# A change to a kernel

A Trainium2 kernel in raw Bass. Each change is traced through the code before it is run; then its result is given, and at the end why.

## The inputs

From the reference program:

~~~python
D_MODEL = 1024
BATCH = 1
SEQ = 512
DEPTH = 2
DEC_BATCH = 8
DEC_SEQ = 1
PAST_LEN = 4096
PAGE_SIZE = 128
N_BRANCH = 4
BR_WIDTH = D_MODEL // N_BRANCH
HEAD_DIM = 64
N_HEADS = BR_WIDTH // HEAD_DIM
RW_H = N_HEADS
RET_H = N_HEADS
GDN_H = N_HEADS
HG_H = N_HEADS
RW_LORA_W = D_MODEL // 16
RW_LORA_A = D_MODEL // 16
RW_LORA_G = D_MODEL // 8
RW_COLS = 3 * BR_WIDTH + RW_LORA_W + RW_LORA_A + RW_LORA_G
RW_GN_EPS = 64e-5
RET_COLS = 4 * BR_WIDTH
ROPE_BASE = 10000.0
GDN_CONV = 4
GDN_CONV_CH = 3 * BR_WIDTH
GDN_COLS = 4 * BR_WIDTH + 2 * GDN_H
HG_COLS = 4 * BR_WIDTH
GATE_COLS = N_BRANCH * D_MODEL
OFF_RET = RW_COLS
OFF_GDN = OFF_RET + RET_COLS
OFF_HG = OFF_GDN + GDN_COLS
OFF_GATE = OFF_HG + HG_COLS
IN_COLS = OFF_GATE + GATE_COLS
D_FF = ((8 * D_MODEL + 3 * 256 - 1) // (3 * 256)) * 256
CHUNK = 64
NORM_EPS = 1e-6
kernel_name = 'hybrid_rwkv7_retnet_gdn_hgrn2_step'
~~~

The reference program's inputs, by name, type and shape:

~~~text
x_prompt: float32 [1, 512, 1024]
x_sample: float32 [8, 1, 1024]
c_prompt: float32 [1, 1024]
c_sample: float32 [8, 1024]
state_rwkv: float32 [2, 8, 4, 64, 64]
state_rwkv_shift: float32 [2, 8, 1, 1024]
state_ret: float32 [2, 8, 4, 64, 64]
state_gdn: float32 [2, 8, 4, 64, 64]
state_gdn_conv: float32 [2, 8, 3, 768]
state_hgrn: float32 [2, 8, 4, 64, 64]
ada_w: float32 [2, 1024, 6144]
ada_b: float32 [2, 6144]
norm_mix_w: float32 [2, 1024]
w_in: float32 [2, 1024, 8200]
rw_mu: float32 [2, 1024]
rw_w0: float32 [2, 256]
rw_w2: float32 [2, 64, 256]
rw_a0: float32 [2, 256]
rw_a2: float32 [2, 64, 256]
rw_g2: float32 [2, 128, 256]
rw_k_k: float32 [2, 256]
rw_k_a: float32 [2, 256]
rw_r_k: float32 [2, 4, 64]
rw_ln_w: float32 [2, 256]
rw_ln_b: float32 [2, 256]
gdn_conv_w: float32 [2, 4, 768]
gdn_a_log: float32 [2, 4]
gdn_dt_bias: float32 [2, 4]
gdn_norm_w: float32 [2, 64]
hg_lb_logits: float32 [2, 256]
hg_norm_w: float32 [2, 256]
w_branch: float32 [2, 4, 256, 1024]
w_out: float32 [2, 1024, 1024]
norm_ffn_w: float32 [2, 1024]
w_gate_up: float32 [2, 1024, 5632]
w_down: float32 [2, 2816, 1024]
final_norm_w: float32 [1024]
~~~

## The kernel

This version passes the check below. Parts that the changes do not touch are left out, as marked.

~~~python
from contextlib import ExitStack
import numpy as np
import concourse.bass as bass
from concourse import mybir
F32 = mybir.dt.float32
F32R = mybir.dt.float32r
U8 = mybir.dt.uint8
ALU = mybir.AluOpType
ACT = mybir.ActivationFunctionType
AX_X = mybir.AxisListType.X
P128 = 128
D = 1024
KT = D // P128
SEQ, DEC = 512, 8
TT = SEQ + DEC
HALF = TT // 2
# ... lines 17 to 22 stand in the diff
NMOD = 1 + DEC
RING = 4
LEVELS = 7
NSLOT = 8
HG, RW, GD, RT = range(4)
PLACE = {RW: 0, RT: 1, GD: 2, HG: 3}
NEXP = -float(np.exp(-0.5))
def columns(*named):
    at, out = 0, {}
# ... lines 32 to 35 left out
PARAMS, NPARAM = columns(
# ... lines 37 to 46 left out
N_ADA_FIRST = 2 * KT
ADA_STEP = 4
N_COND = ADA_STEP * P128
QUARTER = P128 // 4
# ... lines 51 to 61 stand in the diff
def plan_layer():
    def gates(n):
# ... lines 64 to 77 left out
    plan = project(HG)
# ... lines 79 to 87 left out
def first_modulation():
    pairs = [(m, m + ADA_STEP) for m in range(0, N_ADA_FIRST, 2 * ADA_STEP)]
    return [(kind, m) for pair in pairs for kind in ("ada", "turn") for m in pair]
def wall_tiles():
    tiles = [("ada", m) for m in range(N_ADA_FIRST)]
    for kind, n, m in plan_layer():
        if kind == "ada":
            tiles += [("ada", m + j) for j in range(ADA_STEP)]
        if kind in ("proj", "gate"):
# ... lines 97 to 101 left out
class Count:
    def __init__(self):
        self.n = {}
    def next(self, sem):
        self.n[sem.num] = self.n.get(sem.num, 0) + 1
        return self.n[sem.num]
def build(nc, xt, wall, wbranch, wsmall, params, lora, cond, consts, masks, rope, rettab, logits, fnorm, shift,
          convst, states, y_out, pst_out, sst_out, shift_out, conv_out, xsave):
    plan = plan_layer()
    ctx = ExitStack()
    with ctx:
        def sb(name, shape, dt=F32):
            return ctx.enter_context(nc.sbuf_tensor(name, shape, dt))
# ... lines 115 to 119 left out
        def placed(name, at, shape, dt=F32):
# ... lines 121 to 126 left out
        PJ = placed("PJ", at_pj, [P128, 2, 8, TT])
# ... lines 128 to 135 left out
        X = sb("X", [P128, KT, TT])
        MG = X
# ... lines 138 to 142 left out
        GT = sb("GT", [P128, TT])
        CN = sb("CN", [P128, NCONST])
        MK = sb("MK", [P128, LEVELS + 1, P128], U8)
# ... lines 146 to 155 left out
        SHI = sb("SHI", [P128, 8, DEC])
        SHO = sb("SHO", [P128, 8, NMOD])
# ... lines 158 to 163 stand in the diff
        EM = sb("EM", [P128, 2, NC])
        EC = sb("EC", [P128, 2, NC])
# ... lines 166 to 170 left out
        WK = arena[:, 0:at_tok].rearrange("p (w t i) -> p w t i", w=NSLOT, t=2)
        TK = arena[:, at_tok:at_scores].rearrange("p (w c t i) -> p w c t i", w=3, c=NC, t=2)
# ... lines 173 to 179 stand in the diff
        TA = SCF[:, 0:1024].rearrange("p (b v) -> p b v", v=HD)
        TB = SCF[:, 1024:2048].rearrange("p (b v) -> p b v", v=HD)
        ROPE = WK[:, 5]
        RTB = WK[:, 7].rearrange("p t i -> p (t i)")[:, 0:N_RET]
        mx = ctx.enter_context(nc.psum_tensor("mx", [P128, 4, 512], F32))
        gm = ctx.enter_context(nc.psum_tensor("gm", [P128, 2, 2, 512], F32))
        quad = mx[:, :, 0:HALF]
        unit8 = mx[:, 0:2, :].rearrange("p e (x i) -> p (e x) i", x=4)
        unit8b = mx[:, 2:4, :].rearrange("p e (x i) -> p (e x) i", x=4)
        tok4 = [mx[:, 2 * j:2 * j + 2, :].rearrange("p t (c i) -> p t c i", c=NC) for j in range(2)]
        dec2 = [mx[:, 2 * j:2 * j + 2, :].rearrange("p k (b v) -> p (k b) v", v=HD) for j in range(2)]
        H_parts, MG_parts, AF_parts = ({"hi": a, "lo": b} for a, b in ((H_hi, H_lo), (MG_hi, MG_lo), (AF_hi, AF_lo)))
        RK, RB, AK, MT = (SC[:, k] for k in range(4))
        GAM = AK
        def cst(name):
            a, n = CONSTS[name]
            return CN[:, a:a + n]
# ... lines 197 to 205 left out
        def chunked(x):
            return x[:, :, 0:SEQ].rearrange("p t (c i) -> p t c i", c=NC)
        def units(x, n=8):
            return x.unsqueeze(1).to_broadcast([P128, n, P128])
        def matrices(x):
            return x.rearrange("p t i -> p (t i)")[:, 0:1024].rearrange("p (u i) -> p u i", u=8)
        def halves(x, lv, late):
            return x.rearrange("p u (n h i) -> p u n h i", h=2, i=1 << lv)[:, :, :, late, :]
        def packed(x, lv):
            return x.rearrange("p u (n i) -> p u n i", i=1 << lv)
        def dec(x):
            return x[:, :, SEQ:TT]
        def di(i):
# ... lines 219 to 226 stand in the diff
        def pj(n, j):
            return PJ[:, n % 2, 2 * j:2 * j + 2, :]
# ... lines 229 to 238 left out
        gemm_done, evac = s["gemm_done"], [s["evac0"], s["evac1"]]
        gate_used, gate_ready = s["gate_used"], s["gate_ready"]
        mix_done_v, mix_done_a = s["mix_done_v"], s["mix_done_a"]
        operands_v, operands_a = s["operands_v"], s["operands_a"]
        for_scalar, for_vector = s["for_scalar"], s["for_vector"]
        vector_step, scalar_step = s["vector_step"], s["scalar_step"]
        small_loaded, state_free, state_loaded = s["small_loaded"], s["state_free"], s["state_loaded"]
# ... lines 246 to 261 left out
        top, total = WK[:, 0, 0, 8:10], WK[:, 0, 0, 24:26]
        MKF = SCF[:, 0:(LEVELS + 1) * P128].rearrange("p (l i) -> p l i", l=LEVELS + 1)
        with nc.Block() as blk:
            @blk.sync
            def _(sp):
# ... lines 267 to 271 left out
            def _(dve):
                count = Count()
                def step(ins):
                    ins.then_inc(init_step, 1)
                    dve.wait_ge(init_step, count.next(init_step))
# ... lines 277 to 284 left out
                step(dve.tensor_copy(total, LE[:, 0, :]))
                for l in range(1, DEPTH):
# ... lines 287 to 292 stand in the diff
                step(dve.memset(CS[:, :], 0.0))
                step(dve.tensor_tensor(CSK, CI, CG, ALU.mult))
                step(dve.tensor_reduce(PICK[:, :], cst("ident").rearrange("p (c n) -> p n c", c=4)[:, 0:NMOD, :], AX_X, ALU.add))
            @blk.scalar
            def _(act):
# ... lines 298 to 300 left out
                act.activation(LE, LE, ACT.Exp).then_inc(init_act, 1)
        nc.all_engine_barrier()
        with nc.Fori(0, DEPTH) as layer:
# ... lines 304 to 339 left out
            consumer, at = [-1] * N_ADA_FIRST, []
            for x, (kind, n, m) in enumerate(plan):
                if kind in ("proj", "gate"):
                    at.append(x)
                if kind in ("proj", "gate", "ada"):
                    consumer += [x] * (ADA_STEP if kind == "ada" else 1)
            mixing = len(at)
# ... lines 347 to 352 stand in the diff
                if j >= 2:
                    engine.wait_ge(*last_use[splits[j - 2][0]])
            @blk.sync
            def _(sp):
# ... lines 357 to 364 left out
                def load_tile(i):
                    if i >= RING:
                        sp.wait_ge(*last_use[i - RING])
                    sp.dma_start(ring[:, i % RING], wall_l[i]).then_inc(ring_full[i % RING], 16)
# ... lines 369 to 391 left out
            def _(pool):
                zero = cst("zero").unsqueeze(2).to_broadcast([P128, 8, P128])
                pool.wait_ge(small_loaded, 80)
                pool.tensor_tensor(wsm_hi[:, :, :], wsm[:, :, :], zero[:, :, 0:64], ALU.add).then_inc(beta_split, 1)
                pool.wait_ge(beta_split, 1)
                pool.tensor_tensor(wsm_lo[:, :, :], wsm[:, :, :], wsm_hi[:, :, :].bitcast(F32), ALU.subtract
# ... lines 398 to 403 stand in the diff
                        scalar_made += 1
                        pool.wait_ge(hi_made, scalar_made)
                    else:
                        pool.tensor_tensor(hi, ring[:, i % RING], zero, ALU.add).then_inc(pool_step, 1)
# ... lines 408 to 411 left out
            def _(pe):
                count = Count()
                used = [0, 0]
                def operands(most=FILL, sem=operands_v):
                    fill(most)
                    pe.wait_ge(sem, count.next(sem))
                def ring_tile():
                    i = used[0]
                    used[0] += 1
                    pe.wait_ge(ring_full[i % RING], 16 * (i // RING + 1))
                    return ring[:, i % RING]
                def bank():
                    g = used[1]
                    used[1] += 1
                    if g >= 2:
                        pe.wait_ge(evac[g % 2], g // 2)
# ... lines 428 to 451 left out
                def gate(n, m):
# ... lines 453 to 521 left out
                def feature_sums():
# ... lines 523 to 525 left out
                    ins.then_inc(mix_done_a, 1)
# ... lines 527 to 534 left out
                def to_tokens(j, src):
                    for t in range(2):
                        for c in range(NC):
                            ins = pe.transpose(mx[:, 2 * j + t, CH * c:CH * (c + 1)], src[:, t, CH * c:CH * (c + 1)],
                                               cst("ident"))
                    return ins
                def scores(j, cp, kk, qq):
                    for t in range(2):
                        for ci in range(2):
                            for e in range(2):
                                c = slice(CH * (2 * cp + ci), CH * (2 * cp + ci + 1))
                                r = slice(HD * e, HD * (e + 1))
                                x = CH * (2 * t + ci)
# ... lines 548 to 577 stand in the diff
                    V, K, B = TK[:, 0, c], TK[:, 1, c], TK[:, 2, c]
                    Vh = V.rearrange("p t i -> p (t i)")
                    state = ((SM, SN) if n == RW else (S, SM))[c % 2]
                    operands(FILL_CHUNK)
                    if n in (RW, GD):
# ... lines 583 to 588 left out
                        ins.then_inc(mix_done_v, 1)
# ... lines 590 to 592 left out
                        ins.then_inc(mix_done_v, 1)
                        operands(FILL_CHUNK)
                    if c % 2:
                        pe.wait_ge(operands_a, count.next(operands_a))
# ... lines 597 to 602 left out
                    ins.then_inc(mix_done_v, 1)
# ... lines 604 to 616 left out
                    ins.then_inc(mix_done_a, 1)
                    if c % 2:
                        operands(FILL_SHORT, operands_a)
                def samples(n):
# ... lines 621 to 631 left out
                    ins.then_inc(mix_done_v, 1)
                    yield
                def rms_out():
                    operands()
                    head_sums(WK[:, 1]).then_inc(mix_done_a, 1)
                    yield
                    yield
                def hgrn():
# ... lines 640 to 645 left out
                    to_tokens(1, WK[:, 3]).then_inc(mix_done_v, 1)
                    yield
                    for cp in range(2):
                        for lv in range(LEVELS + 1):
                            operands()
                            if lv == 0:
                                scores(lv % 2, cp, pj(HG, 1), pj(HG, 0)).then_inc(mix_done_v, 1)
                            else:
                                scores(lv % 2, lv % 2, WK[:, 6], WK[:, 5]).then_inc(mix_done_v, 1)
# ... lines 655 to 660 left out
                def rwkv():
# ... lines 662 to 664 left out
                    for k, t in ((0, 6), (1, 6), (2, 7)):
                        operands(FILL, operands_a)
                        over_pair(lambda tt: LO[:, k, P128 * tt:P128 * (tt + 1)],
                                  lambda tt: PJ[:, 1, t, :]).then_inc(mix_done_a, 1)
                    yield
                    operands()
                    head_sums(WK[:, 4]).then_inc(mix_done_a, 1)
                    yield
                    operands()
                    head_sums(WK[:, 4]).then_inc(mix_done_v, 1)
                    yield
                    yield
                    operands()
                    to_tokens(0, pj(RW, 2))
# ... lines 679 to 685 stand in the diff
                        scores(1, cp, WK[:, 1], WK[:, 6]).then_inc(mix_done_v, 1)
                        yield
                        operands()
# ... lines 689 to 695 stand in the diff
                    yield from samples(RW)
                    operands()
                    head_sums(WK[:, 3]).then_inc(mix_done_v, 1)
                    yield
                    operands()
                    head_sums(WK[:, 0]).then_inc(mix_done_a, 1)
                    yield
                    yield
                def gdn():
                    for _ in range(6):
                        yield
                    for _ in range(2):
                        operands()
                        head_sums(WK[:, 0]).then_inc(mix_done_a, 1)
                        yield
                    operands()
                    over_pair(lambda t: CN[0:4, CONSTS["sel"][0] + P128 * t:CONSTS["sel"][0] + P128 * (t + 1)],
                              lambda t: AB[0:4, :]).then_inc(mix_done_v, 1)
                    operands()
                    over_pair(lambda t: CN[32:36, CONSTS["sel"][0] + P128 * t:CONSTS["sel"][0] + P128 * (t + 1)],
                              lambda t: AB[32:36, :]).then_inc(mix_done_v, 1)
                    yield
                    yield
                    operands()
                    to_tokens(0, WK[:, 2])
                    to_tokens(1, WK[:, 4]).then_inc(mix_done_v, 1)
# ... lines 722 to 728 stand in the diff
                            for e in range(2):
                                ins = pe.matmul(mx[:, e, 256 * t:256 * (t + 1)], cst(("row0", "row64")[e]),
                                                WK[:, 3, t, 256 * cp:256 * (cp + 1)], start=True, stop=True)
                        ins.then_inc(mix_done_v, 1)
                        yield
                        operands()
# ... lines 735 to 741 stand in the diff
                    yield from samples(GD)
                    yield from rms_out()
                def retention():
                    for j in range(2):
                        operands()
                        over_pair(lambda t: cst("rot"), lambda t: pj(RT, j)[:, t, :]).then_inc(mix_done_v, 1)
# ... lines 748 to 750 left out
                    to_tokens(1, WK[:, 3]).then_inc(mix_done_v, 1)
                    yield
                    for cp in range(2):
                        operands()
                        scores(0, cp, pj(RT, 1), pj(RT, 0)).then_inc(mix_done_v, 1)
# ... lines 756 to 777 left out
                for m in range(KT):
                    for _ in large(MG_parts, due=None if m else (lambda k: pe.wait_ge(x_ready, k + 1))):
# ... lines 780 to 803 left out
            def _(act):
                count = Count()
                g = [0]
                def step(ins, sem=scalar_step):
                    ins.then_inc(sem, 1)
                    act.wait_ge(sem, count.next(sem))
                def from_vector():
                    act.wait_ge(for_scalar, count.next(for_scalar))
                def products():
                    act.wait_ge(mix_done_a, count.next(mix_done_a))
                def rsqrt(out, src, scale, eps, sem=for_vector):
                    step(act.activation(out, src, ACT.Ln, scale=scale, bias=cst(eps)))
                    step(act.activation(out, out, ACT.Exp, scale=-0.5), sem)
# ... lines 817 to 822 left out
                def take_modulation(n, m):
                    src, done = large_done(N_COND)
                    act.activation(AD[n][m // ADA_STEP % 2], src[:, 0, :], ACT.Copy).then_inc(done, 1)
# ... lines 826 to 835 left out
                def round_weights():
# ... lines 837 to 840 left out
                    if j < len(splits):
                        wait_for_tile(act, j)
                        act.activation(w_hi[:, j % 2], ring[:, splits[j][0] % RING], ACT.Copy).then_inc(hi_made, 1)
                def load_states(n):
                    act.wait_ge(state_free, n + 1)
# ... lines 846 to 860 left out
                def take_chunk(c, out):
                    products()
# ... lines 863 to 875 stand in the diff
                    step(act.activation(q4(WK[:, 1]), q4(WK[:, 1]), ACT.Exp, scale=-0.5))
                    dst = pj(n, 3) if n == HG else WK[:, 2]
# ... lines 878 to 880 left out
                def hgrn():
                    load_states(HG)
                    x = pj(HG, 1)
                    act.wait_ge(evac[0], (g[0] + 1) // 2)
                    act.wait_ge(evac[1], g[0] // 2)
# ... lines 886 to 914 left out
                    yield from rms_out(HG)
                def rwkv():
# ... lines 917 to 922 stand in the diff
                    from_vector()
                    step(act.activation(PJ[0:64, 1, 6, :], PJ[0:64, 1, 6, :], ACT.Tanh))
# ... lines 925 to 944 left out
                    step(act.activation(WK[:, 6, :, p], WK[:, 6, :, p], ACT.Exp))
# ... lines 946 to 951 stand in the diff
                        yield from inverse()
# ... lines 953 to 963 left out
                def gdn():
# ... lines 965 to 967 left out
                    act.wait_ge(evac[0], (g[0] + 1) // 2)
                    act.wait_ge(evac[1], g[0] // 2)
# ... lines 970 to 992 left out
                    step(act.activation(WK[:, 5, :, p], WK[:, 3, :, p], ACT.Exp))
# ... lines 994 to 1000 stand in the diff
                        yield
# ... lines 1002 to 1031 left out
                for x, (kind, n, m) in enumerate(plan):
# ... lines 1033 to 1038 left out
                    elif kind == "proj":
                        src, done = large_done()
                        act.activation(h2(PJ[:, n % 2, m, :]), src, ACT.Copy).then_inc(done, 1)
                    elif kind == "beta":
                        src, done = large_done()
                        act.activation(h2(AB[:, :]), src[0:64], ACT.Copy).then_inc(done, 1)
# ... lines 1045 to 1073 left out
                for f in range(FT):
                    src, _ = large_done()
# ... lines 1076 to 1089 left out
            def _(dve):
                count = Count()
                g = [0]
                tt, ts, stt = dve.tensor_tensor, dve.tensor_scalar, dve.scalar_tensor_tensor
                MUL, ADD, SUB = ALU.mult, ALU.add, ALU.subtract
                p = slice(0, SEQ)
                def step(ins, sem=vector_step):
                    ins.then_inc(sem, 1)
                    dve.wait_ge(sem, count.next(sem))
                def issue(ins, sem=vector_step):
                    ins.then_inc(sem, 1)
                    count.next(sem)
                def from_scalar():
                    dve.wait_ge(for_vector, count.next(for_vector))
                def products():
                    dve.wait_ge(mix_done_v, count.next(mix_done_v))
# ... lines 1106 to 1109 left out
                def taken(ins, sem):
                    ins.then_inc(sem, 1)
                    dve.wait_ge(sem, (g[0] + 1) // 2)
                def projected(n):
                    dve.wait_ge(evac[0], (g[0] + 1) // 2)
                    dve.wait_ge(evac[1], g[0] // 2)
# ... lines 1116 to 1142 left out
                def to_end(out, src):
                    x = chunked(src)
# ... lines 1145 to 1177 stand in the diff
                            step(ts((SM, SN)[c % 2][:, t, :], S[:, t, :], EM[:, t, c:c + 1], None, MUL),
                                 (vector_step, operands_v)[t])
# ... lines 1180 to 1197 left out
                    sem = operands_v if c == 1 or (c == 0 and n != RW) or (c == 2 and n != RW) else vector_step
                    issue(stt(then[:, 0, :], now[:, 0, :], CD[:, 0, c:c + 1], ST[:, 0, :], MUL, ADD))
                    step(stt(then[:, 1, :], now[:, 1, :], CD[:, 1, c:c + 1], ST[:, 1, :], MUL, ADD),
                         sem)
# ... lines 1202 to 1307 left out
                def rwkv():
# ... lines 1309 to 1357 left out
                    step(tt(WK[:, 0, :, p], WK[:, 0, :, p], WK[:, 3, :, p], MUL), operands_v)
                    products()
# ... lines 1360 to 1367 stand in the diff
                        step(tt(RB, unit8b, units(cst("incl")), MUL), operands_v)
# ... lines 1369 to 1375 stand in the diff
                            chunk(RW, 2 * cp + ci)
                            yield
# ... lines 1378 to 1393 left out
                def gdn():
# ... lines 1395 to 1445 left out
                    take_tokens(0, 0)
                    take_tokens(2, 1, operands_v)
# ... lines 1448 to 1455 stand in the diff
                            for t in range(2):
# ... lines 1457 to 1463 left out
                        step(tt(GAM, GAM, units(cst("incl")), MUL), operands_v)
# ... lines 1465 to 1471 stand in the diff
                            chunk(GD, 2 * cp + ci)
# ... lines 1473 to 1517 left out
                def split_sum(m):
                    from_scalar()
                    step(tt(MG_lo[:, m, :], MG[:, m, :], MG_hi[:, m, :].bitcast(F32), SUB), x_ready)
# ... lines 1521 to 1526 left out
                def add_square(k, sem=vector_step):
                    step(tt(H[:, 0, :], H[:, 0, :], H[:, k, :], ADD), sem)
# ... lines 1529 to 1547 left out
                for kind, n, m in plan:
# ... lines 1549 to 1554 left out
                    else:
                        g[0] += 1
                        dve.wait_ge(evac[(g[0] - 1) % 2], (g[0] + 1) // 2)
                        src, done = large_done()
                        if n == HG:
                            dve.wait_ge(x_saved, 16)
                            taken(tt(h2(MG[:, m, :]), src, h2(GT[:, :]), MUL), done)
# ... lines 1562 to 1570 stand in the diff
                    residual(m, 2 * KT)
                    if m:
# ... lines 1573 to 1578 left out
                def split_inner(f, sem):
                    from_scalar()
                    step(tt(AF_lo[:, f, :], AT[:, f % 2, :], AF_hi[:, f, :].bitcast(F32), SUB), sem)
# ... lines 1582 to 1594 left out
        with nc.Block() as blk:
            @blk.vector
            def _(dve):
# ... lines 1598 to 1610 left out
            def _(pe):
# ... lines 1612 to 1617 left out
            def _(act):
# ... lines 1619 to 1625 left out
            def _(sp):
# ... lines 1627 to 1667 left out
    for lv in range(LEVELS):
# ... lines 1669 to 1684 left out
def kernel(**inputs):
# ... lines 1686 to 1708 left out
    for i, (kind, m) in enumerate(wall_tiles()):
# ... lines 1710 to 1720 left out
    def put(name, x):
        at, n = PARAMS[name]
# ... lines 1723 to 1749 left out
        args.append(nc.dram_tensor(name, x.shape, mybir.dt.from_np(x.dtype), kind="ExternalInput").ap())
# ... lines 1751 to 1753 left out
        args.append(nc.dram_tensor(name, shape, F32, kind="ExternalOutput").ap())
# ... lines 1755 to 1766 left out
~~~

## The check

Each version is built for the chip and then run in the instruction-level simulator with its race detector on. The run must end, and the outputs must be finite and agree with the reference within bounds. A version can fail by a data race, a semaphore race, a deadlock, NaN or inf, wrong values, a read of memory that it has not written, or a refusal by the build. The simulator fills memory that was never written with NaN and refuses most reads of bytes that still belong to an earlier tile. The race detector takes semaphore waits and drains, with what follows from them, as order. Queue order serves between TensorE's matmuls and transposes, except in the row-tile case below; on another engine it does not order a compute instruction's write after an earlier compute instruction's read, whatever the distance. It also counts as data races, when nothing orders them, two engines on one PSUM bank and 32-partition quadrant, reads included; two matmuls from different row tiles of one tiling mode into one bank and quadrant; and two Pool instructions in which different Q7 cores both read or both write the same 16 partitions, the cores being counted from each operand's start partition. A wait on an engine's compute instruction covers its earlier compute instructions. Most reads of SBUF or PSUM bytes last written under another tensor's name are refused, padding included.

## Change 1, to the kernel above

~~~diff
--- before.py
+++ after.py
@@ -17,6 +17,8 @@
 DEPTH = 2
 HD = 64
 CH = 128
+BLK = 32
+SBLK = BLK // 2
 NC = SEQ // CH
 D_FF = 2816
 FT = D_FF // P128
@@ -51,11 +53,12 @@
 FILL, FILL_SHORT, FILL_CHUNK = 30, 0, 8
 PARTS = (("lo", "hi"), ("hi", "lo"), ("hi", "hi"))
 PARTS_BESIDE = {HG: 4, RW: 2, GD: 0, RT: 2}
-BEFORE = {HG: [12, 8, 8, 8, 8], RW: [7, 11, 7, 12, 10, 10, 8, 8],
-          GD: [4, 4, 4, 4, 4, 6, 4, 4, 10, 8, 8, 4],
+DIAGONAL = 5
+BEFORE = {HG: [12, 8, 8, 8, 8], RW: [7, 11, 7, 12, 10, 10, 8, 8] + [5] * DIAGONAL,
+          GD: [4, 4, 4, 4, 4, 6, 4, 4, 10, 8, 8, 4] + [5] * DIAGONAL,
           RT: [8, 4, 8]}
-PAIR = {HG: [4] * (LEVELS + 1) + [4, 4], RW: [3, 3] + [1] * LEVELS + [4, 4],
-        GD: [4, 4] + [1] * LEVELS + [4, 4], RT: [3, 3, 3]}
+PAIR = {HG: [4] * (LEVELS + 1) + [4, 4], RW: [3, 3, 3, 3, 4, 4],
+        GD: [4, 4, 3, 3, 4, 4], RT: [3, 3, 3]}
 AFTER = {HG: [8, 4, 4, 4], RW: [8, 4, 4, 4, 4], GD: [8, 4, 4, 4], RT: [8, 4, 4, 4]}
 IDLE = {n: BEFORE[n] + 2 * PAIR[n] + AFTER[n] for n in range(4)}
 STAGES = {n: len(x) for n, x in IDLE.items()}
@@ -158,6 +161,7 @@
         CVI = sb("CVI", [P128, 6, 3, DEC])
         CVO = sb("CVO", [P128, 6, 3, NMOD])
         mark = sb("mark", [4, 1])
+        HALVES = sb("HALVES", [P128, 2])
         NA = sb("NA", [4, 1])
         GC = sb("GC", [P128, 2, NC, 2])
         CD = sb("CD", [P128, 2, NC])
@@ -173,7 +177,8 @@
         SCF = arena[:, at_scores:at_scores + 4096]
         SC = SCF.rearrange("p (k u i) -> p k u i", k=4, u=8)
         GRF = arena[:, at_scores + 4096:at_scores + 6144]
-        M = GRF[:, 0:1024].rearrange("p (u i) -> p u i", u=8)
+        TOP = GRF[:, 0:512].rearrange("p (u i) -> p u i", u=8)
+        PRODUCT = GRF[:, 512:1024].rearrange("p (u i) -> p u i", u=8)
         LT = GRF[:, 1024:2048].rearrange("p (u i) -> p u i", u=8)
         SD = GRF[:, 0:1024].rearrange("p (b v) -> p b v", v=HD)
         RHS, U, ST = GRF[:, 1024:1280], GRF[:, 1280:1536], GRF[:, 1536:1792].rearrange("p (t i) -> p t i", t=2)
@@ -219,8 +224,11 @@
             return DI[:, i, :].rearrange("p (t b) -> p t b", t=2)
         def dib(i):
             return DI[:, i, :].unsqueeze(2).to_broadcast([P128, 16, HD])
-        W = matrices(WK[:, 7])
-        L_LEVEL = {RW: (matrices(WK[:, 5]), matrices(PJ[:, 1, 6:8, :])), GD: (matrices(WK[:, 4]), matrices(WK[:, 2]))}
+        INV, INVT = (WK[:, 7].rearrange("p t i -> p (t i)")[:, a:a + 512].rearrange("p (u i) -> p u i", i=BLK)
+                     for a in (0, 512))
+        COLUMNS = {n: WK[:, w].rearrange("p t i -> p (t i)") for n, w in ((RW, 5), (GD, 4))}
+        DECAY = WK[:, 2].rearrange("p t i -> p (t i)")[:, 0:512].rearrange("p (u i) -> p u i", i=BLK)
+        ROWS, COLS = SCF[:, 0:1024], SCF[:, 1024:2048]
         AD = {n: [room[:, j, 0:N_COND] for j in range(2)] for n, room in
               ((HG, WK[:, 7]), (RW, PJ[:, 1, 0:2]), (GD, PJ[:, 0, 4:6]), (RT, WK[:, 4]))}
         i64b = cst("i64").unsqueeze(1).to_broadcast([P128, 16, HD])
@@ -287,6 +295,9 @@
                     step(dve.tensor_tensor(total, total, LE[:, l, :], ALU.add))
                 step(dve.reciprocal(total, total))
                 step(dve.memset(LB[:, 0, :], 0.0))
+                step(dve.tensor_reduce(WK[:, 3, 0, 0:8].rearrange("p (h q) -> p q h", h=2),
+                                       cst("ident").rearrange("p (q h x) -> p q h x", h=2, x=SBLK), AX_X, ALU.add))
+                step(dve.tensor_reduce(HALVES[:, :], WK[:, 3, 0, 0:8].rearrange("p (h q) -> p h q", h=2), AX_X, ALU.add))
                 for l in range(1, DEPTH):
                     step(dve.tensor_tensor(LE[:, l, :], LE[:, l, :], total, ALU.mult))
                     step(dve.tensor_tensor(LB[:, l, :], LB[:, l - 1, :], LE[:, l, :], ALU.add))
@@ -347,6 +358,11 @@
             on_scalar = {j for j, (i, _) in enumerate(splits)
                          if j >= mixing + 2 or (j >= 2 and consumer[i - RING] <= at[j - 2])}
             rounds_after = {at[j - 2]: j in on_scalar for j in range(2, mixing + 2)}
+            products, pool_sums = len(first_modulation()), {}
+            for x, (kind, n, m) in enumerate(plan):
+                products += 2 if kind == "gate" else kind != "mix"
+                if kind == "gate" and n in (RW, GD):
+                    pool_sums[at.index(x)] = (m, products)
             def wait_for_tile(engine, j):
                 i = splits[j][0]
                 engine.wait_ge(ring_full[i % RING], 16 * (i // RING + 1))
@@ -398,6 +414,11 @@
                                    ).then_inc(beta_split, 1)
                 scalar_made = 0
                 for j, (i, _) in enumerate(splits):
+                    for jx in range(max(0, j - 2), j):
+                        if jx in pool_sums and (jx == j - 2 or i - RING < len(consumer) and consumer[i - RING] > at[jx]):
+                            m, product = pool_sums.pop(jx)
+                            pool.wait_ge(evac[(product - 1) % 2], (product + 1) // 2)
+                            pool.tensor_tensor(MG[:, m, :], MG[:, m, :], GT[:, :], ALU.add).then_inc(gate_used, 1)
                     wait_for_tile(pool, j)
                     hi = w_hi[:, j % 2]
                     if j in on_scalar:
@@ -548,30 +569,46 @@
                                 ins = pe.matmul(mx[:, 2 * j + e, x:x + CH], kk[r, t, c], qq[r, t, c],
                                                 start=True, stop=True)
                     return ins
-                def inverse(n):
-                    operands()
+                def diagonal_scores(bank, kk, qq):
+                    for t in range(2):
+                        for c in range(NC):
+                            for b in range(CH // BLK):
+                                for e in range(2):
+                                    s = slice(CH * c + BLK * b, CH * c + BLK * (b + 1))
+                                    r = slice(HD * e, HD * (e + 1))
+                                    x = BLK * ((2 * e + t) * NC + c)
+                                    ins = pe.matmul(mx[BLK * b:BLK * (b + 1), bank, x:x + BLK], kk[r, t, s], qq[r, t, s],
+                                                    start=True, stop=True)
+                    return ins
+                def inverse(cp):
+                    def blocks():
+                        for u in range(8):
+                            for a in (0, 2 * BLK):
+                                yield u, u // 2 * NC + 2 * cp + u % 2, slice(a, a + BLK), slice(a + BLK, a + 2 * BLK)
+                    operands(FILL_SHORT)
+                    for u, m, i, j in blocks():
+                        ins = pe.matmul(mx[j, 0, BLK * u:BLK * (u + 1)], LT[i, u, j], INV[i, m, :], start=True, stop=True)
+                    ins.then_inc(mix_done_a, 1)
+                    operands(FILL_SHORT, operands_a)
+                    for u, m, i, j in blocks():
+                        ins = pe.matmul(mx[i, 1, BLK * u:BLK * (u + 1)], PRODUCT[j, u, 0:BLK], INVT[j, m, :],
+                                        start=True, stop=True)
+                        if i.start == 0:
+                            ins = pe.matmul(mx[j, 2, BLK * u:BLK * (u + 1)], INVT[j, m, :], PRODUCT[j, u, 0:BLK],
+                                            start=True, stop=True)
+                    ins.then_inc(mix_done_v, 1)
+                    yield
+                    top, low = slice(0, 2 * BLK), slice(2 * BLK, 4 * BLK)
+                    operands(FILL_SHORT)
                     for u in range(8):
-                        ins = pe.transpose(mx[:, u // 4, CH * (u % 4):CH * (u % 4 + 1)], L_LEVEL[n][0][:, u, :], cst("ident"))
+                        ins = pe.matmul(mx[low, 3, HD * u:HD * (u + 1)], LT[top, u, low], TOP[top, u, :], start=True, stop=True)
+                    ins.then_inc(mix_done_a, 1)
+                    operands(FILL_SHORT, operands_a)
+                    for u in range(8):
+                        ins = pe.matmul(mx[top, 0, HD * u:HD * (u + 1)], PRODUCT[low, u, :], MT[low, u, low],
+                                        start=True, stop=True)
                     ins.then_inc(mix_done_v, 1)
                     yield
-                    for lv in range(1, LEVELS):
-                        l = L_LEVEL[n][lv % 2]
-                        for g in range(2):
-                            operands(FILL_SHORT)
-                            for u in range(4 * g, 4 * g + 4):
-                                ins = pe.matmul(mx[:, g, CH * (u % 4):CH * (u % 4 + 1)], l[:, u, :], M[:, u, :],
-                                                start=True, stop=True)
-                            ins.then_inc(mix_done_a, 1)
-                        for g in range(2):
-                            operands(FILL_SHORT, operands_a)
-                            for h, (a, b) in enumerate(((W, MT), (MT, W))[:1 if lv == LEVELS - 1 else 2]):
-                                for u in range(4 * g, 4 * g + 4):
-                                    x = 256 * h + 64 * (u % 4)
-                                    ins = pe.matmul(mx[:, 2 + g, x:x + 64].rearrange("p (n i) -> p n i", i=1 << lv),
-                                                    a[:, u, :], halves(b[:, u:u + 1, :], lv, 1 - h)[:, 0],
-                                                    start=True, stop=True)
-                            ins.then_inc(mix_done_v, 1)
-                        yield
                 def chunk(n, c, qin, ain):
                     cs = slice(CH * c, CH * (c + 1))
                     heads = [(t, e, (e * 2 + t) * 2 + c % 2, HD * (2 * t + e)) for t in range(2) for e in range(2)]
@@ -679,7 +716,10 @@
                     to_tokens(1, pj(RW, 1)).then_inc(mix_done_v, 1)
                     operands()
                     to_tokens(0, WK[:, 1]).then_inc(mix_done_v, 1)
-                    yield
+                    diagonal_scores(2, WK[:, 1], WK[:, 0]).then_inc(mix_done_v, 1)
+                    yield
+                    for _ in range(DIAGONAL):
+                        yield
                     for cp in range(2):
                         operands()
                         scores(0, cp, pj(RW, 1), WK[:, 6])
@@ -689,7 +729,7 @@
                         scores(0, cp, pj(RW, 1), WK[:, 0])
                         scores(1, cp, WK[:, 1], WK[:, 0]).then_inc(mix_done_v, 1)
                         yield
-                        yield from inverse(RW)
+                        yield from inverse(cp)
                         for ci in range(2):
                             chunk(RW, 2 * cp + ci, WK[:, 6], WK[:, 0])
                             yield
@@ -722,7 +762,16 @@
                     yield
                     operands()
                     to_tokens(0, WK[:, 3]).then_inc(mix_done_v, 1)
-                    yield
+                    for t in range(2):
+                        for e in range(2):
+                            for b in range(CH // BLK):
+                                s = slice(BLK * b, BLK * (b + 1))
+                                pe.matmul(mx[s, 2, CH * (2 * e + t):CH * (2 * e + t + 1)], cst(("row0", "row64")[e])[:, s],
+                                          chunked(WK[:, 3])[:, t, :, s], start=True, stop=True)
+                    diagonal_scores(3, pj(GD, 1), WK[:, 1]).then_inc(mix_done_v, 1)
+                    yield
+                    for _ in range(DIAGONAL):
+                        yield
                     for cp in range(2):
                         operands()
                         for t in range(2):
@@ -735,7 +784,7 @@
                         scores(0, cp, pj(GD, 1), pj(GD, 0))
                         scores(1, cp, pj(GD, 1), WK[:, 1]).then_inc(mix_done_v, 1)
                         yield
-                        yield from inverse(GD)
+                        yield from inverse(cp)
                         for ci in range(2):
                             chunk(GD, 2 * cp + ci, WK[:, 6], WK[:, 5])
                             yield
@@ -863,13 +912,17 @@
                     step(act.activation(out[:, :, CH * c:CH * (c + 1)],
                                         mx[:, 2, 0:256].rearrange("p (t i) -> p t i", t=2), ACT.Copy), operands_a)
                 def inverse():
-                    yield
-                    for _ in range(1, LEVELS):
-                        for g in range(2):
-                            products()
-                            step(act.activation(W[:, 4 * g:4 * g + 4, :], mx[:, g, :].rearrange("p (u i) -> p u i", u=4),
-                                                ACT.Copy), operands_a)
-                        yield
+                    products()
+                    for a, sem in ((BLK, scalar_step), (3 * BLK, operands_a)):
+                        r = slice(a, a + BLK)
+                        step(act.activation(PRODUCT[r, :, 0:BLK], mx[r, 0, 0:8 * BLK].rearrange("p (u i) -> p u i", u=8),
+                                            ACT.Copy), sem)
+                    yield
+                    products()
+                    r = slice(2 * BLK, 4 * BLK)
+                    step(act.activation(PRODUCT[r, :, :], mx[r, 3, :].rearrange("p (u i) -> p u i", u=8), ACT.Copy),
+                         operands_a)
+                    yield
                 def rms_out(n):
                     products()
                     step(act.activation(q4(WK[:, 1]), quad, ACT.Ln, scale=1.0 / HD, bias=cst("eps")))
@@ -917,6 +970,7 @@
                     act.wait_ge(rows_ready, 1)
                     act.dma_start(of_layer(shift_out).rearrange("l p k n -> (l p) k n"), SHO[:, :, :]
                                   ).then_inc(rows_stored, 16)
+                    step(act.activation(MT, units(cst("zero").to_broadcast([P128, P128])), ACT.Copy))
                     yield
                     yield
                     yield
@@ -946,6 +1000,8 @@
                     step(act.activation(WK[:, 0, :, p], WK[:, 0, :, p], ACT.Exp), for_vector)
                     yield
                     yield
+                    for _ in range(DIAGONAL):
+                        yield
                     for cp in range(2):
                         yield
                         yield
@@ -994,7 +1050,11 @@
                     step(act.activation(WK[:, 4, :, p], WK[:, 4, :, p], ACT.Exp), for_vector)
                     yield
                     yield
-                    yield
+                    from_vector()
+                    step(act.activation(DECAY, DECAY, ACT.Exp), for_vector)
+                    yield
+                    for _ in range(DIAGONAL):
+                        yield
                     for cp in range(2):
                         from_vector()
                         step(act.activation(GAM, GAM, ACT.Exp), for_vector)
@@ -1145,33 +1205,76 @@
                     return tt(chunked(out), x[:, :, :, CH - 1:CH].to_broadcast([P128, 2, NC, CH]), x, SUB)
                 def take_tokens(which, j, sem=vector_step):
                     step(dve.tensor_copy(TK[:, which].rearrange("p c t i -> p t c i"), tok4[j]), sem)
+                def diagonal_inverse(n, blocks, sem):
+                    def doubled(x):
+                        return x[:, 0:1056].rearrange("p (n x) -> p n x", n=2)
+                    def square(x, a, i):
+                        return x[:, 0:a * i * i].rearrange("p (n j k) -> p n j k", n=a, k=i)
+                    l = ROWS.rearrange("p (i j) -> p i j", j=BLK)
+                    cols = doubled(SCF[:, 1024:])[:, :, 0:SBLK * BLK].rearrange("p n (j k) -> p n j k", k=BLK)
+                    wide = COLUMNS[n]
+                    picked = wide[:, 0:2 * 272].rearrange("p (n x) -> p n x", n=2)[:, :, 0:256].rearrange(
+                        "p n (j k) -> p n j k", k=BLK)[:, :, :, 0:SBLK]
+                    c = wide[:, 0:512].rearrange("p (f j i) -> p f j i", f=2, i=BLK)
+                    part = wide[:, 768:1024].rearrange("p (n j k) -> p n j k", n=2, k=SBLK)
+                    issue(dve.memset(COLS, 0.0))
+                    issue(dve.memset(c[:, 1, :, 0:SBLK], 0.0))
+                    step(dve.transpose(ROWS, blocks.rearrange("p u i -> p i u").unsqueeze(2).to_broadcast(
+                        [P128, BLK, 2, 4 * NC])), sem)
+                    step(dve.memset(COLS[:, 0:1024:BLK + 1], 1.0))
+                    for i in range(1, SBLK):
+                        if i in (9, 13):
+                            yield
+                        t = square(GRF, 2, i)
+                        step(tt(t, doubled(SCF[:, BLK * i:])[:, :, 0:i].unsqueeze(2).to_broadcast([P128, 2, i, i]),
+                                cols[:, :, 0:i, 0:i], MUL))
+                        step(dve.tensor_reduce(cols[:, :, 0:i, i], t, AX_X, ADD, negate=True))
+                    for f in range(2):
+                        (issue, step)[f](ts(part[:, f], cols[:, f, SBLK // 2:, 0:SBLK], HALVES[:, 1:2], None, MUL))
+                    for f in range(2):
+                        (issue, step)[f](stt(picked[:, f], cols[:, f, 0:SBLK // 2, 0:SBLK], HALVES[:, 0:1], part[:, f], MUL, ADD))
+                    yield
+                    t = GRF.rearrange("p (i j k) -> p i j k", i=SBLK, k=SBLK)
+                    y = wide[:, 768:896].rearrange("p (j i) -> p j i", i=SBLK)
+                    step(tt(t, l[:, SBLK:, 0:SBLK].unsqueeze(2).to_broadcast([P128, SBLK, SBLK // 2, SBLK]),
+                            c[:, 0, :, 0:SBLK].unsqueeze(1).to_broadcast([P128, SBLK, SBLK // 2, SBLK]), MUL))
+                    step(dve.tensor_reduce(y.rearrange("p j i -> p i j"), t, AX_X, ADD))
+                    yield
+                    step(tt(t, cols[:, 1, :, 0:SBLK].rearrange("p k i -> p i k").unsqueeze(2).to_broadcast(
+                        [P128, SBLK, SBLK // 2, SBLK]), y.unsqueeze(1).to_broadcast([P128, SBLK, SBLK // 2, SBLK]), MUL))
+                    step(dve.tensor_reduce(c[:, 0, :, SBLK:].rearrange("p j i -> p i j"), t, AX_X, ADD, negate=True))
+                    for f in range(2):
+                        step(dve.transpose(INV[:, :, SBLK * f:SBLK * (f + 1)].rearrange("p u (h j) -> p j h u", h=2),
+                                           c[:, f]))
+                    issue(dve.memset(TOP[0:BLK, :, BLK:], 0.0))
+                    step(dve.transpose(INVT, INV))
+                    yield
                 def inverse(n, cp):
-                    l = L_LEVEL[n]
-                    step(tt(l[0], LT, units(MK[:, 0, :]), MUL), operands_v)
-                    issue(tt(MT, units(cst("ident")), l[0], SUB))
-                    step(tt(l[1], LT, units(MK[:, 1, :]), MUL))
-                    products()
-                    for g in range(2):
-                        u = slice(4 * g, 4 * g + 4)
-                        step(tt(M[:, u, :], units(cst("ident"), 4), unit8[:, u, :], SUB), operands_v)
-                    yield
-                    for lv in range(1, LEVELS):
-                        if lv < LEVELS - 1:
-                            step(tt(l[(lv + 1) % 2], LT, units(MK[:, lv + 1, :]), MUL))
-                        for g in range(2):
-                            products()
-                            u = slice(4 * g, 4 * g + 4)
-                            x, y = (packed(mx[:, 2 + g, 256 * h:256 * (h + 1)].rearrange("p (u i) -> p u i", u=4), lv)
-                                    for h in range(2))
-                            m, mt = halves(M[:, u, :], lv, 0), halves(MT[:, u, :], lv, 1)
-                            if lv < LEVELS - 1:
-                                issue(tt(mt, mt, x, SUB))
-                                step(tt(m, m, y, SUB), operands_v)
-                            else:
-                                step(tt(mt, mt, x, SUB), operands_v if n == GD and g else vector_step)
-                                if g and cp:
-                                    step(dve.memset(mark[:, :], 0.0), state_free)
-                        yield
+                    def of_pair(x, r):
+                        return x[r].rearrange("p (g c) i -> p g c i", c=NC)[:, :, 2 * cp:2 * cp + 2, :]
+                    def by_unit(x, r, i):
+                        return x[r, :, i].rearrange("p (g c) i -> p g c i", c=2)
+                    for b in range(CH // BLK):
+                        r = slice(BLK * b, BLK * (b + 1))
+                        issue(dve.tensor_copy(by_unit(MT, r, r), of_pair(INVT, r)))
+                        if b < 2:
+                            issue(dve.tensor_copy(by_unit(TOP, r, r), of_pair(INV, r)))
+                    products()
+                    for a in (0, 2 * BLK):
+                        r = slice(a, a + BLK)
+                        issue(ts(MT[r, :, a + BLK:a + 2 * BLK], mx[r, 1, 0:8 * BLK].rearrange("p (u i) -> p u i", u=8),
+                                 -1.0, None, MUL))
+                    r = slice(BLK, 2 * BLK)
+                    step(ts(TOP[r, :, 0:BLK], mx[r, 2, 0:8 * BLK].rearrange("p (u i) -> p u i", u=8), -1.0, None, MUL),
+                         operands_v)
+                    yield
+                    products()
+                    top, low = slice(0, 2 * BLK), slice(2 * BLK, 4 * BLK)
+                    step(ts(MT[top, :, low], mx[top, 0, :].rearrange("p (u i) -> p u i", u=8), -1.0, None, MUL),
+                         operands_v if n == GD else vector_step)
+                    if cp:
+                        step(dve.memset(mark[:, :], 0.0), state_free)
+                    yield
                 def chunk(n, c):
                     if n == RW:
                         for t in range(2):
@@ -1360,8 +1463,10 @@
                     take_tokens(0, 0)
                     take_tokens(1, 1, operands_v)
                     products()
-                    take_tokens(2, 0, operands_v)
-                    yield
+                    take_tokens(2, 0)
+                    yield
+                    products()
+                    yield from diagonal_inverse(RW, mx[:, 2, :].rearrange("p (u i) -> p u i", i=BLK), operands_v)
                     for cp in range(2):
                         products()
                         issue(tt(RK, unit8, units(cst("incl")), MUL))
@@ -1369,7 +1474,7 @@
                         yield
                         products()
                         issue(tt(AK, unit8, units(cst("strict")), MUL))
-                        step(dve.tensor_copy(LT, unit8b))
+                        step(dve.tensor_copy(LT, unit8b), operands_v)
                         yield
                         yield from inverse(RW, cp)
                         for ci in range(2):
@@ -1448,8 +1553,17 @@
                     yield
                     products()
                     cols = mx[:, 0:2, :].rearrange("p t (c e x) -> p t c e x", c=NC, e=2)[:, :, :, :, 0]
-                    step(dve.tensor_copy(GC[:, :, :, :], cols), operands_v)
-                    yield
+                    step(dve.tensor_copy(GC[:, :, :, :], cols))
+                    products()
+                    by_block = lambda x: x.rearrange("p (e y) i -> p e y i", e=2)
+                    rows, heads = (mx[:, j, :].rearrange("p (u i) -> p u i", i=BLK) for j in (2, 3))
+                    step(tt(by_block(DECAY), by_block(rows), GC.rearrange("p t c e -> p e (t c)").unsqueeze(3).to_broadcast(
+                        [P128, 2, 2 * NC, BLK]), SUB))
+                    step(ts(DECAY, DECAY, 0.0, None, ALU.min), for_scalar)
+                    from_scalar()
+                    step(tt(DECAY, heads, DECAY, MUL), operands_v)
+                    yield
+                    yield from diagonal_inverse(GD, DECAY, vector_step)
                     for cp in range(2):
                         products()
                         for e in range(2):
@@ -1465,7 +1579,7 @@
                         yield
                         products()
                         issue(tt(RB, unit8, GAM, MUL))
-                        step(tt(LT, unit8b, GAM, MUL))
+                        step(tt(LT, unit8b, GAM, MUL), operands_v)
                         yield
                         yield from inverse(GD, cp)
                         for ci in range(2):
@@ -1562,9 +1676,12 @@
                             step(dve.tensor_copy(NA[:, :], NA[:, :]), gate_used)
                         else:
                             taken(tt(h2(GT[:, :]), src, h2(GT[:, :]), MUL), done)
-                            step(tt(MG[:, m, :], MG[:, m, :], GT[:, :], ADD), gate_used)
-                            if n == RT and m:
-                                split_sum(m - 1)
+                            if n == RT:
+                                if m == 0:
+                                    dve.wait_ge(gate_used, 3 * KT)
+                                step(tt(MG[:, m, :], MG[:, m, :], GT[:, :], ADD), gate_used)
+                                if m:
+                                    split_sum(m - 1)
                 split_sum(KT - 1)
                 for m in range(KT):
                     dve.wait_ge(x_loaded[m // 2], 16)
~~~

### Trace

1. Hunks in order.
- Constants `BLK` = 32, `SBLK` = 16, `DIAGONAL` = 5; `BEFORE` and `PAIR` get new stage counts.
- New tile `HALVES`; `M` gives way to `TOP` (GRF 0:512) and `PRODUCT` (GRF 512:1024); new views `INV`, `INVT` (WK[:, 7]), `COLUMNS`, `DECAY`, `ROWS`, `COLS`.
- Init: two reduces build `HALVES` through WK[:, 3].
- `pool_sums`: the RW and GD gate sums move to Pool, waiting on `evac`, incrementing `gate_used`.
- PE: `diagonal_scores` and a block `inverse(cp)` on `mx` banks 0 to 3; calls in `rwkv` and `gdn`.
- ACT: new `inverse`, zeroing of `MT`, Exp of `DECAY`.
- DVE: `diagonal_inverse`, new `inverse`, moved `operands_v` increments, a wait `gate_used >= 3 * KT`.

2. Stage counts. PE `rwkv` before the pair loop had 8 yields and now has 8 + 5 = 13 = len(`BEFORE[RW]`). Per pair: 2 score yields, 2 in `inverse`, 2 chunks = 6 = len(`PAIR[RW]`). DVE `diagonal_inverse` yields at i = 9, at i = 13, after `picked`, after `y`, and at the end: 5. ACT adds 5 yields, and its `inverse` has 2. GD is 12 + 5 on all three engines. The counts agree.

3. `operands_v` in RW. The increment of `take_tokens(2, 0, operands_v)` moves to `dve.transpose(ROWS, ...)` through `sem`. It frees PE's first `operands()` for cp 0, after both bank 0/1 and bank 2 have been read. Per pair, the old code had 1 + 2 + 2·5 increments, plus 1 for GD. The new code has the `LT` copy (met by the first `operands(FILL_SHORT)`), the `TOP` step (met by the second), and the last step for GD. `mix_done_a` and `operands_a` have 2 each per `inverse` on both sides. `mix_done_v` has 2 there, and the extra one from `diagonal_scores` meets an added `products()`. Balanced.

4. Row tiles in `diagonal_scores`. K is 64, so `r` = 0:64 for e = 0 and 64:128 for e = 1: two row tiles. The output is `mx[BLK * b:BLK * (b + 1), bank, x:x + BLK]` with `x = BLK * ((2 * e + t) * NC + c)`.
- t = 0, c = 0, b = 0, e = 0: partitions 0:32, bank 2, columns 0:32, operands `kk[0:64]`, `qq[0:64]`.
- Next instruction, e = 1: partitions 0:32, bank 2, columns 256:288, operands on 64:128.
- Middle, t = 0, c = 2, b = 1: partitions 32:64, columns 64:96 and 320:352.
- Last, t = 1, c = 3, b = 3: partitions 96:128, columns 224:256 and 480:512.

Do the two heads share a bank and quadrant? `bank` is one argument for the whole call, so only the column depends on e. The passing `scores` writes `mx[:, 2 * j + e, ...]`, one bank per row tile; the new function drops that. Both matmuls have the same tile size, 64 rows by 32 columns, so one tiling mode. No wait stands between them: the only `then_inc` is on the last instruction. The Trainium skill, "PSUM — Partial Sum Buffer", states that different row tiles may not access one bank at once and that software must synchronise them, also at disjoint columns. The check excludes row tiles from queue order. This is a data race, first in `diagonal_scores(2, WK[:, 1], WK[:, 0])` of `rwkv` in layer 0, and again on bank 3 in `gdn`.

5. What runs before that point? Init: `cst("ident")` as [p, 4, 2, 16] reduces to [p, 4, 2], stored as (h q) in WK[:, 3, 0, 0:8]. The second reduce gives `HALVES` [128, 2], the parity of p // 16. Both use `step`, and `top` and `total` lie in WK[:, 0]. The wait for the load of `CN` is in left-out lines. Nothing printed faults here.

6. The `MT` zeroing on ACT writes SCF 3072:4096 in stage 0 of `rwkv`. `hgrn` runs before it; whether it still uses SC[:, 3] is left out, and `act.wait_ge(rows_ready, 1)` precedes. The source is a stride-0 broadcast of `cst("zero")`, fp32 in SBUF. Its later DVE writers sit behind `from_scalar` waits on later ACT steps, which cover it.

7. Pool sums. The counter gives a gate two products, and the second is evacuated by DVE's `taken(tt(GT, src, GT, MUL), done)`. Pool waits `evac[(product - 1) % 2] >= (product + 1) // 2`, the same form as DVE's wait on `g[0]`, provided DVE's `g` counts the same kinds; those lines are left out. `gate_used` gets 8 increments from HG on DVE and 8 each from RW and GD on Pool: 24 = `3 * KT`, the value RT's first sum waits for. All three operands start at partition 0 in SBUF, so each Q7 core keeps its own 16 partitions. Placement before `wait_for_tile(pool, j)` depends on the omitted plan and cannot be run by hand. RW gate sums follow the RW mixer's results, so they do not precede step 4.

8. PE `inverse`, first group: `i` = 0:32 writes partitions 32:64 of bank 0 and `i` = 64:96 writes 96:128, so different row tiles hit different quadrants. Second group: row tile 32 writes bank 1 quadrant 0 and bank 2 quadrant 1; row tile 96 writes bank 1 quadrant 2. The 64-row groups each use one row tile. Bank 0 was read by `issue(tt(AK, unit8, ...))`, covered by the wait on the later `LT` step. These are separated correctly, which leaves step 4 as the exception.

9. `INV` and `INVT` readers. PE reads them after the `LT` increment, which follows `step(dve.transpose(INVT, INV))`. DVE's copies into `MT` and `TOP` are issued without waits. PE reads `TOP` after the `operands_v` step that follows them. `TOP[0:32, :, 32:]` is zeroed once, and whether `chunk` writes GRF 0:512 between pairs shows only through `RHS`, `U`, `ST`, which start at 1024. In range.

10. Build legality. `doubled(SCF[:, BLK * i:])` needs 1056 elements from at most 480 of 4096, and `square(GRF, 2, 15)` needs 450 of 2048. `tt(DECAY, heads, DECAY, MUL)` has one PSUM input. Outputs at partition 96 and operands at 96:128 are listed tile positions. `dve.transpose` with a four-dimensional, broadcast PSUM source and `negate=True` on `tensor_reduce` are new; the Trainium skill does not say whether these forms build. `HALVES` adds 8 bytes before padding.

11. Weighing. The semaphore and stage counts close. A refusal of the new transposes would come first but rests on unknown builder behaviour. The Pool placement is only a possible hang. The unordered matmuls from row tiles 0 and 64 into bank 2, quadrant 0, are in program text on every schedule and come in the first RW mixer. The forecast is a data race there.

Verdict before the run: it fails with a data race (chance of passing: 7 in 100).

### Result

The version failed with a data race.

~~~text
PsumBankConflict: PSUM bank conflict (core 0): PE WRITE(mx) and the earlier PE WRITE(mx) both use PSUM bank 2, partitions 0-31, and nothing orders them: the earlier instruction is PE instruction #1570 and engine PE is only synchronized with PE instructions through #1532. PSUM collision: two Tensor Engine matmuls from different row tiles (stationary operands at SBUF partitions 0 and 64, tiling mode 64x32) write the same PSUM bank quadrant (partitions 0-31 and 0-31) without ordering. The PE array runs different row tiles of one tiling mode concurrently; on trn2 this is NRT error 1004 (PSUM_COLLISION) at 4 or more fp32 columns per matmul and silently wrong sums at 1-2 columns.
Prior Instruction I-3723 :  PE Matmult out=[dt.float32@mx_set+1024:[[2048, 32], [1, 32]]] in=[dt.float32@arena_53_set:[[17536, 64], [1, 32]], dt.float32@arena_53_set+1040:[[17536, 64], [1, 32]]] start_tensor_calc=True stop_tensor_calc=True tile_size=(64, 32) tile_position=(0, 0) 
Current Instruction I-3724 :  PE Matmult out=[dt.float32@mx_set+1280:[[2048, 32], [1, 32]]] in=[dt.float32@arena_53_set+1122304:[[17536, 64], [1, 32]], dt.float32@arena_53_set+1123344:[[17536, 64], [1, 32]]] start_tensor_calc=True stop_tensor_calc=True tile_size=(64, 32) tile_position=(64, 0) 
~~~

## Trying a fix

Step 4 of the trace found this fault: the message's I-3723 (tile position (0, 0)) and I-3724 (tile position (64, 0)) are the e = 0 and e = 1 matmuls, whose outputs `mx_set+1024` and `mx_set+1280` are columns 0 and 256 of bank 2. Each row tile needs its own bank, in `gdn` too.

~~~diff
--- before.py
+++ after.py
@@ -570,5 +570,5 @@
                                                 start=True, stop=True)
                     return ins
-                def diagonal_scores(bank, kk, qq):
+                def diagonal_scores(kk, qq):
                     for t in range(2):
                         for c in range(NC):
@@ -577,6 +577,6 @@
                                     s = slice(CH * c + BLK * b, CH * c + BLK * (b + 1))
                                     r = slice(HD * e, HD * (e + 1))
-                                    x = BLK * ((2 * e + t) * NC + c)
-                                    ins = pe.matmul(mx[BLK * b:BLK * (b + 1), bank, x:x + BLK], kk[r, t, s], qq[r, t, s],
+                                    x = 2 * BLK * (t * NC + c)
+                                    ins = pe.matmul(mx[BLK * b:BLK * (b + 1), 2 + e, x:x + BLK], kk[r, t, s], qq[r, t, s],
                                                     start=True, stop=True)
                     return ins
@@ -717,5 +717,5 @@
                     operands()
                     to_tokens(0, WK[:, 1]).then_inc(mix_done_v, 1)
-                    diagonal_scores(2, WK[:, 1], WK[:, 0]).then_inc(mix_done_v, 1)
+                    diagonal_scores(WK[:, 1], WK[:, 0]).then_inc(mix_done_v, 1)
                     yield
                     for _ in range(DIAGONAL):
@@ -767,7 +767,9 @@
                             for b in range(CH // BLK):
                                 s = slice(BLK * b, BLK * (b + 1))
-                                pe.matmul(mx[s, 2, CH * (2 * e + t):CH * (2 * e + t + 1)], cst(("row0", "row64")[e])[:, s],
-                                          chunked(WK[:, 3])[:, t, :, s], start=True, stop=True)
-                    diagonal_scores(3, pj(GD, 1), WK[:, 1]).then_inc(mix_done_v, 1)
+                                r = slice(HD * e, HD * (e + 1))
+                                out = mx[s, 2 + e, 256 * t:256 * (t + 1)].rearrange("p (c i) -> p c i", c=NC)
+                                pe.matmul(out[:, :, BLK:2 * BLK], cst(("row0", "row64")[e])[r, s],
+                                          chunked(WK[:, 3])[r, t, :, s], start=True, stop=True)
+                    diagonal_scores(pj(GD, 1), WK[:, 1]).then_inc(mix_done_v, 1)
                     yield
                     for _ in range(DIAGONAL):
@@ -1467,5 +1469,6 @@
                     yield
                     products()
-                    yield from diagonal_inverse(RW, mx[:, 2, :].rearrange("p (u i) -> p u i", i=BLK), operands_v)
+                    pairs = mx[:, 2:4, :].rearrange("p e (u i) -> p (e u) i", i=2 * BLK)
+                    yield from diagonal_inverse(RW, pairs[:, :, 0:BLK], operands_v)
                     for cp in range(2):
                         products()
@@ -1557,5 +1560,6 @@
                     products()
                     by_block = lambda x: x.rearrange("p (e y) i -> p e y i", e=2)
-                    rows, heads = (mx[:, j, :].rearrange("p (u i) -> p u i", i=BLK) for j in (2, 3))
+                    pairs = mx[:, 2:4, :].rearrange("p e (u i) -> p (e u) i", i=2 * BLK)
+                    rows, heads = pairs[:, :, BLK:2 * BLK], pairs[:, :, 0:BLK]
                     step(tt(by_block(DECAY), by_block(rows), GC.rearrange("p t c e -> p e (t c)").unsqueeze(3).to_broadcast(
                         [P128, 2, 2 * NC, BLK]), SUB))
~~~

Row tile 0 now writes only bank 2 and row tile 64 only bank 3, in both mixers, and no semaphore count moves. The readers keep the order (e, t, c) with a step of 64 columns. In `gdn` the decay rows share each 64-column slot, and cutting K to 64 likely keeps their value, since `row0` and `row64` seem to pick one row each. The untested vector transposes, the Pool sums and the reuse of `SCF` may still hide a second fault. Chance of passing: 60 in 100.

The patched version passed the check.

The pass confirms that both `diagonal_scores` calls and their readers now agree; the patched version was not run on a chip. It cures the fault without a new wait and keeps the change whole. The forecast's "writes only bank 2" holds for the new diagonal products; `inverse` also writes `mx[low, 3, ...]` from row tile 0. Narrowing K of the decay rows rested on left-out constants and was not tested alone. No other place to mend shows.

## Why change 1 failed

The rule comes from the message and the Trainium skill's "PSUM — Partial Sum Buffer": matmuls from different row tiles of one tiling mode may not write one bank and quadrant at once, and software has to order them. Before the change, `scores` kept the two heads apart through `mx[:, 2 * j + e, ...]`. A chip would be harmed too: at 32 fp32 columns per matmul the skill page gives error 1004.

The trace in hindsight. Step 4 decided it, and its bank, quadrant, columns and tile size are those of the message.

The repeat on bank 3 in `gdn` was not reached in the failing run, since the check stopped earlier; the patched version no longer has it. The doubt of step 10 is settled for the build: the broadcast `dve.transpose`, in the patched version with units 64 columns apart in `rwkv`, and `negate=True` were accepted. The patched version keeps the Pool sums, so its pass settles the hang left open in step 7, for the simulator only. Steps 5, 6 and 7 rested on left-out lines, and so did part of step 9, because the vector body of `chunk` is printed only in part.

To carry over. When new matmuls take operands from different partition ranges with K below 128, work out the PSUM bank and 32-partition quadrant of each row tile's output. Disjoint columns in one bank and quadrant do not separate different row tiles of one tiling mode; a different bank, a different quadrant or a wait does.
